# A change to a kernel

A Trainium2 kernel in raw Bass. Each change is traced through the code before it is run; then its result is given, and at the end why.

## The inputs

From the reference program:

~~~python
D_MODEL = 1024
BATCH = 1
SEQ = 512
DEPTH = 1
CHUNK = 64
BAND_PREV = 8
BAND = (BAND_PREV + 1) * CHUNK
REL_CLIP = 256
N_REL = REL_CLIP + CHUNK
W_A = D_MODEL // 2
HEAD_A = 64
H_A = W_A // HEAD_A
W_B = D_MODEL // 2
HEAD_B = 64
H_B = W_B // HEAD_B
DECAY_LORA = 64
A_LORA = 64
GATE_LORA = 128
D_FF = 4 * D_MODEL
ATT_COLS = 3 * W_A
RWKV_COLS = 3 * W_B + DECAY_LORA + A_LORA + GATE_LORA
GATE_COLS = 2 * D_MODEL
IN_COLS = ATT_COLS + RWKV_COLS + GATE_COLS
RMS_EPS = 1e-6
GN_EPS = HEAD_B * 1e-5
NEG_INF = -1e30
DEPTH_2 = 2
N_EVEN = (DEPTH_2 + 1) // 2
N_ODD = DEPTH_2 // 2
MIX_WIDTH = D_MODEL
HALF = MIX_WIDTH // 2
ML_HEADS = 4
ML_HD = HALF // ML_HEADS
ML_CHUNK = 64
FOX_HEADS = 8
FOX_HD = HALF // FOX_HEADS
FOX_QBLOCK = 128
SSM_HEADDIM = 64
SSM_HEADS = HALF // SSM_HEADDIM
SSM_GROUPS = 2
SSM_HPG = SSM_HEADS // SSM_GROUPS
SSM_STATE = 128
SSM_CONV = 4
SSM_CHUNK = 128
SSM_CONV_CH = HALF + 2 * SSM_GROUPS * SSM_STATE
POOL_WINDOWS = (2, 4, 8, 16)
FFN_CONV = 3
def setup_inputs(seed=0):
    out = dict(first_inputs(seed))
    for name, value in second_inputs(seed + 1).items():
        if name != "x":
            out[name + "_2"] = value
    return out
def setup_inputs(seed=0):
    import zlib
    import numpy as np
    out = dict(_drawn_inputs(seed))
    spreads = {}
    factors = {'ev_ml_norm_2': 8.0,
     'od_conv_b_2': 8.0,
     'od_d_skip_2': 8.0,
     'od_ssm_norm_2': 8.0,
     'od_pool_b_2': 8.0,
     'od_pool_scale_2': 2.824,
     'ffn_conv_b_2': 6.562}
    for name, (base, spread) in spreads.items():
        noise = np.random.default_rng([zlib.crc32(name.encode()), seed]).standard_normal(out[name].shape)
        drawn = base * np.exp(spread * noise) if base else spread * noise
        out[name] = __import__('jax').numpy.asarray(drawn.astype(out[name].dtype))
    for name, factor in factors.items():
        out[name] = (out[name] * factor).astype(out[name].dtype)
    return out
~~~

## The kernel

This version passes the check below. Parts that the changes do not touch are left out, as marked.

~~~python
from contextlib import ExitStack
import numpy as np
import concourse.bass as bass
from concourse import mybir
F32 = mybir.dt.float32
F32R = mybir.dt.float32r
BF16 = mybir.dt.bfloat16
I32 = mybir.dt.int32
ALU = mybir.AluOpType
ACT = mybir.ActivationFunctionType
AX_X = mybir.AxisListType.X
P = 128
T = 512
# ... lines 14 to 18 left out
HEADS = 8
HD = 64
# ... lines 21 to 23 left out
DIAG_PAD = 704
# ... lines 25 to 53 left out
VECTORS = [("pre_mix_g", 8), ("gate_bias", 16), ("shift_mu", 14), ("w0", 4), ("a0", 4), ("k_k", 4),
# ... lines 55 to 60 left out
CONSTANTS = [("ident", 128), ("same_head", 128), ("levels", HD * (LEVELS - 2)),
# ... lines 62 to 69 left out
    at, out = 0, {}
# ... lines 71 to 76 left out
        self.sem, self.base = sem, 0
    def at(self, n):
        return self.base + n
# ... lines 80 to 83 left out
        self.sem, self.n = sem, 0
# ... lines 85 to 88 left out
    def link(self, eng, ins):
        eng.wait_ge(self.sem, self.mark(ins))
UNIT_HALF = UNIT // 2
UNIT_HALVES = [slice(i * UNIT_HALF * P, (i + 1) * UNIT_HALF * P) for i in range(2)]
class Weights:
# ... lines 94 to 105 left out
    def free(self, ins, signal=None, n=0):
# ... lines 107 to 115 left out
    def load(self, sp, upto=None):
# ... lines 117 to 132 left out
    def round_half(self, act, scalar):
# ... lines 134 to 138 left out
        part = UNIT_HALVES[n]
# ... lines 140 to 162 left out
def network(nc, x_t, vectors, constants, rel_rev, stream, bias_line, bias_rows, gate_rows, out_t):
    n_units = stream.shape[0]
    ctx = ExitStack()
    with ctx:
        def sb(name, shape, dt=F32):
            return ctx.enter_context(nc.sbuf_tensor(name, shape, dt))
        def sem(name):
            return ctx.enter_context(nc.semaphore(name))
# ... lines 171 to 201 left out
        ps = ctx.enter_context(nc.psum_tensor("ps", [P, 8, T], F32))
# ... lines 203 to 205 left out
        def c(name, i=0, n=None, rows=P):
            a, m = con_cols[name]
            return con[0:rows, a + i:a + i + (m if n is None else n)]
        ident = c("ident")
        eps_of = {RMS_EPS: c("eps", 0, 1), LN_EPS: c("eps", 1, 1), GN_EPS: c("eps", 2, 1)}
        one = ones[:, 0:1]
        dve_chain = Chain(sem("dve_chain"))
# ... lines 213 to 241 left out
        zero_out = Signal(sem("zero_out"))
        zero_out2 = Signal(sem("zero_out2"))
# ... lines 244 to 254 left out
        V, S, TE, G = nc.vector, nc.scalar, nc.tensor, nc.gpsimd
        def bank(b, a=0, n=T, rows=slice(0, P)):
            return ps[rows, b, a:a + n]
        def tok(k, c0, n=P):
            return slice(c0 * P, c0 * P + n)
        def half(hh):
            return slice(HD * (hh % 2), HD * (hh % 2) + HD)
# ... lines 262 to 309 left out
        def product(pe, n_tiles, n_k, rhs, read, before=None, beside=None, prior=None, late=None):
# ... lines 311 to 403 left out
        def in_pairs(dve, first, second, alone=None, n=KD):
# ... lines 405 to 568 left out
        def ssm_norm():
# ... lines 570 to 576 left out
            def act(a):
# ... lines 578 to 581 left out
                for t in range(4):
                    a.wait_ge(norm_dve.sem, norm_dve.at(t + 3))
                    S.activation(ssm_split[:, 0, t, :], w[:, YS + t, :], ACT.Copy).then_inc(norm_high.sem, 1)
# ... lines 585 to 613 left out
        def split_rows(dve, rows, n, tile, j, rest, rounded, done=None):
            left, part = w[0:n, rest, :], w[0:n, rounded, 0:256].bitcast(BF16)
# ... lines 616 to 651 left out
        def stage_qkv():
# ... lines 653 to 658 left out
            def _(pe):
                def unit_blocks(m, k):
                    return (wts.split[:, m, h, k * P:(k + 1) * P] for h in range(2))
# ... lines 662 to 672 left out
                def part(m, first):
# ... lines 674 to 727 left out
            def _(act):
# ... lines 729 to 751 left out
                for m in range(AT_FIRST, N):
                    wts.round_high(act, S, m + SPLIT)
                    t = m - AT_FIRST
                    if t < KD:
                        act.wait_ge(norm_dve.sem, norm_dve.at(t + 3))
                        S.activation(xs[:, 0, t, :], w[:, SPARE[t % 2], :], ACT.Copy).then_inc(norm_high.sem, 1)
            @block.vector
            def _(dve):
# ... lines 760 to 774 left out
                V.tensor_copy(line[:, 0:REL_CLIP],
                              w[0:HEADS, 0, 0:1].to_broadcast([HEADS, REL_CLIP])).then_inc(dve_out.sem, 1)
# ... lines 777 to 820 left out
        def stage_band():
# ... lines 822 to 965 left out
            def _(act):
# ... lines 967 to 973 left out
                def copy(p):
                    if p >= 2:
                        act.wait_ge(pe_out2.sem, pe_out2.at(p - 1))
                    for hh in range(2):
                        act.wait_ge(pe_out.sem, pe_out.at(2 * p + hh + 1))
                        S.activation(pt[p % 2][hh][:, 0:width(p)], bank(TURN + hh, 0, width(p)),
                                     ACT.Copy).then_inc(act_out2.sem, 1)
# ... lines 981 to 1013 left out
        R, K, VV, CW, CG = 0, 8, 12, 16, 17
        AA, KK, GG, EE, AT, BO = 26, 30, 34, 38, 42, 46
        LW, CM = (18, 19, 22, 23), (20, 21, 24, 25)
        def stage_rwkv_in():
# ... lines 1018 to 1055 left out
            def keys(act, t):
                act.wait_ge(dve_out.sem, dve_out.at(t + 3))
                S.activation(w[:, KK + t, :], w[:, K + t, :], ACT.Identity, scale=v("k_k", t))
                S.activation(w[:, AT + t, :], w[:, K + t, :], ACT.Square, scale=v("k_k", t)).then_inc(act_out.sem, 1)
# ... lines 1060 to 1070 left out
            def exps(act, t):
# ... lines 1072 to 1080 left out
                S.activation(col[:, 32 + 4 * t:36 + 4 * t], cm[:, P - 1::P], ACT.Copy).then_inc(side_act.sem, 1)
# ... lines 1082 to 1191 left out
            act_out2.close(4)
            side_pe.close(PE_SPREAD)
# ... lines 1194 to 1200 stand in the diff
        def stage_rwkv_chunks():
            z = w[:, ZS, :]
# ... lines 1203 to 1211 stand in the diff
                return 3 if first else 3 - pe_token(g, ch)
# ... lines 1213 to 1219 stand in the diff
                eng.wait_ge(sig[g].sem, sig[g].at(ch * per + n))
            def wait_pe(eng, g, ch, n):
                wait(eng, pe_s, g, ch, n, PE_YZ)
            def wait_dve(eng, g, ch, n):
# ... lines 1224 to 1231 stand in the diff
                return w[rows, UT[g], 256 + i * HD:256 + (i + 1) * HD]
            def xx(g, i, rows):
                return w[rows, XX[g], i * HD:(i + 1) * HD]
            def four(ap):
                return ap.rearrange("p (a t) -> p a t", a=4)
            def wide(m, rows=P):
                return m.unsqueeze(1).to_broadcast([rows, 4, HD])
            def cols(ch):
# ... lines 1240 to 1251 stand in the diff
            GATE_BANK = 3
            FIRST_ROW = len(EARLY_GATES)
            HALF_K = KD // 2
            STAGED_IN = (0, 1, 1, 0)
# ... lines 1256 to 1269 stand in the diff
                        TE.matmul(out, high, xs[:, 0, k, :], start=(k == k0), stop=False)
                        yield
# ... lines 1272 to 1278 left out
                def token_major(g, ch):
                    if ch:
                        wait_act(pe, g, ch - 1, ACT_Y)
                    for j, src in enumerate((KK, K, VV)):
# ... lines 1283 to 1285 left out
                        for a in range(2):
                            ins = TE.transpose(bank(4 * g + j // 2, (j % 2) * 256 + a * P, P),
                                               w[:, src + 2 * g + a, cols(ch)], ident)
# ... lines 1289 to 1324 stand in the diff
                                moved_block(i, r)
                        for r in (UPPER, LOWER):
                            ins = turned_block(g, i, r)
                    ins.then_inc(pe_s[g].sem, 1)
# ... lines 1329 to 1335 stand in the diff
                    wait_act(pe, g, ch, ACT_T if l == 1 else act_level(l - 1))
                    if l == 1:
                        wait_dve(pe, g, ch, DVE_M)
                def level_x(l, g, ch):
                    ready_x(l, g, ch)
# ... lines 1341 to 1352 stand in the diff
                    wait_dve(pe, g, ch, dve_level(l, "x"))
                    for i in range(4):
                        for r in (UPPER, LOWER):
                            ins_t = t_block(l, g, i, r)
                        if i == 0:
                            ready_x(l_x, h, ch)
                        for r in (UPPER, LOWER):
                            ins_x = x_block(h, i, r)
                    ins_t.then_inc(pe_s[g].sem, 1)
                    ins_x.then_inc(pe_s[h].sem, 1)
                def level_u(l, g, ch):
                    wait_dve(pe, g, ch, dve_level(l, "x"))
                    for i in range(4):
# ... lines 1366 to 1432 stand in the diff
                        pe.wait_ge(ready_out.sem, ready_out.at(1))
                        pe.wait_ge(dve_out.sem, dve_out.at(-1))
# ... lines 1435 to 1443 left out
                    for g in range(2):
                        turn(g, ch)
                        for _ in range(AFTER_TURNS[g]):
# ... lines 1447 to 1499 stand in the diff
                    V.tensor_tensor(state(g), state(g), before, ALU.mult)
# ... lines 1501 to 1548 stand in the diff
                            add_u(l - 1)(1, ch)
# ... lines 1550 to 1567 stand in the diff
                    n = ap.shape[-1]
                    return S.activation(ap, ones[:, 0:n], ACT.Copy, scale=0.0)
                def token_major(g, ch):
                    wait_pe(act, g, ch, pe_token(g, ch))
                    S.activation(w[:, BK[g], :], bank(4 * g), ACT.Copy)
                    S.activation(w[:, VTOK, g * 256:(g + 1) * 256], bank(4 * g + 1, 0, 256),
                                 ACT.Copy).then_inc(act_s[g].sem, 1)
                def inverse(g, ch):
# ... lines 1576 to 1606 stand in the diff
                        act.wait_ge(norm_pool.sem, norm_pool.at(1))
                    elif ch == 3:
                        act.wait_ge(*row_done(FIRST_ROW))
                    act.wait_ge(tile_ready.sem, tile_ready.at(ch + 1))
# ... lines 1611 to 1634 stand in the diff
            def _(pool):
                def sum_halves(j):
                    pool.wait_ge(read_act.sem, read_act.at(2 * j + 2))
# ... lines 1638 to 1645 stand in the diff
                    sum_halves(j)
# ... lines 1647 to 1653 stand in the diff
                                 ).then_inc(row_done(FIRST_ROW + j)[0], 16)
# ... lines 1655 to 1657 left out
            zero_out.close(1)
            ready_out.close(2)
            side_pe.close(NT)
            zero_out2.close(1)
# ... lines 1662 to 1665 left out
        def stage_merge():
# ... lines 1667 to 1679 left out
            def part(a):
# ... lines 1681 to 1742 left out
            def _(act):
                def high_in(t):
                    S.activation(mix_split[:, 0, t, :], w[:, t, :], ACT.Copy).then_inc(norm_high.sem, 1)
# ... lines 1746 to 1835 left out
        def stage_linear(n_k, src, mode, out=None, sums=None, before=None, prior=tile_read, scaled=False,
# ... lines 1837 to 1871 left out
            def _(act):
# ... lines 1873 to 1875 left out
                for m in range(KD):
                    wts.round_high(act, S, (block0 + (m + 1) * n_k) // UNIT + SPLIT)
                    if m == 0 and scaled:
                        act.wait_ge(dve_out2.sem, dve_out2.at(1))
                        act.wait_ge(tile_read.sem, tile_read.at(1))
                        S.activation(first_high[:, 0, :], xt(0), ACT.Copy).then_inc(side_act.sem, 1)
# ... lines 1882 to 1945 left out
        def stage_relu2_up(before=None, prior=None):
# ... lines 1947 to 1970 left out
            def _(act):
# ... lines 1972 to 1978 left out
                for m in range(n_tiles):
# ... lines 1980 to 1986 left out
                    S.activation(hidden1[:, 0, m, :], w[:, SQ + m % 2, :], ACT.Copy).then_inc(high_out.sem, 1)
# ... lines 1988 to 2019 left out
        ROWS = 28
        ML_PARTS, FORGET_PARTS = ROWS + 4, ROWS + 5
# ... lines 2022 to 2025 left out
        def stage_even_in():
# ... lines 2027 to 2031 left out
            rows = ((0, 4, "ev_bi"), (4, 4, "ev_bf"), (8, 8, "ev_bff"))
            def row(i, n=8):
# ... lines 2034 to 2056 left out
            def gates_dve(dve, m):
# ... lines 2058 to 2061 left out
                elif m == 4:
# ... lines 2063 to 2065 left out
                    for j, n in ((1, 4), (2, 8)):
                        dve_chain.link(dve, V.tensor_scalar(row(j + 3, n), row(j, n), -1.0, None, ALU.mult))
                        V.tensor_tensor(row(j + 3, n), row(j, n), row(j + 3, n), ALU.max).then_inc(side_dve.sem, 1)
# ... lines 2069 to 2075 left out
                if m == 6:
                    V.tensor_tensor(row(0, 4), row(0, 4), row(1, 4), ALU.subtract).then_inc(side_dve.sem, 1)
# ... lines 2078 to 2080 left out
                elif m in (9, 13):
                    n, first, tile = {9: (8, ROWS + 3, FORGET_PARTS), 13: (4, ROWS, ML_PARTS)}[m]
# ... lines 2083 to 2139 left out
        def stage_even_mix():
# ... lines 2141 to 2157 left out
            def ml_steps(n):
                first = pair_steps(n_pairs - 1)
# ... lines 2160 to 2174 left out
            def own(i):
# ... lines 2176 to 2585 left out
        def stage_conv_ffn_up(layer):
# ... lines 2587 to 2617 left out
            def _(dve):
# ... lines 2619 to 2625 left out
                def join(j):
                    act_gate = w[:, y0 + 4 + j % 2, :]
                    value = w[:, y0 + 2 * j % 4, :]
                    dve.wait_ge(act_out2.sem, act_out2.at(j + 1))
                    dve_chain.link(dve, V.tensor_tensor(act_gate, act_gate, w[:, y0 + (2 * j + 1) % 4, :], ALU.mult))
                    V.tensor_tensor(value, act_gate, value, ALU.mult).then_inc(dve_out.sem, 1)
                    dve.wait_ge(high_out.sem, high_out.at(j + 1))
                    V.tensor_tensor(hidden2[:, 1, j, :], value, hidden2[:, 0, j, :].bitcast(F32),
                                    ALU.subtract).then_inc(low_out.sem, 1)
# ... lines 2635 to 2658 left out
        def stage_odd_in():
# ... lines 2660 to 2707 left out
            def dt_act(act, m):
# ... lines 2709 to 2713 left out
                elif m == 13:
                    act.wait_ge(side_dve.sem, side_dve.at(3))
                    S.activation(col[:, 64:104], bank(5, 32, 40), ACT.Exp).then_inc(falls_out.sem, 1)
                    for n, width in enumerate((T, 2 * P)):
                        act.wait_ge(keys_turned.sem, keys_turned.at(n + 1))
                        S.activation(w[:, BTOK + n, 0:width], bank(6 + n, 0, width), ACT.Copy).then_inc(keys_kept.sem, 1)
            def dt_dve(dve, m):
# ... lines 2721 to 2731 left out
                elif m == 9:
# ... lines 2733 to 2738 left out
                    V.tensor_tensor(drops.rearrange("p (a h) -> p a h", a=2),
                                    c("ident", 0, 8, rows=8).unsqueeze(1).to_broadcast([8, 2, 8]),
                                    drop.unsqueeze(2).to_broadcast([8, 2, 8]), ALU.mult).then_inc(side_dve.sem, 1)
# ... lines 2742 to 2789 left out
            def _(act):
# ... lines 2791 to 2807 left out
                for n, m in enumerate(ODD_ORDER):
# ... lines 2809 to 2811 left out
                    if m >= 12:
                        if n >= 2:
                            act.wait_ge(tile_read.sem, tile_read.at(n - 1))
                        S.activation(padded[0][:, 16:16 + T], bank(n % 4), ACT.Copy).then_inc(act_out.sem, 1)
# ... lines 2816 to 2880 left out
        def stage_ssd():
# ... lines 2882 to 2990 left out
            def _(act):
# ... lines 2992 to 3001 left out
                def high(t):
                    S.activation(pool_split[:, 0, t, :], w[:, PO + t, :], ACT.Copy).then_inc(norm_high.sem, 1)
# ... lines 3004 to 3010 left out
                S.activation(w[:, STATES[0], :], bank(STATE_BANKS[0]), ACT.Copy).then_inc(first_out.sem, 1)
# ... lines 3012 to 3133 left out
def blocks(m):
    k, n = m.shape
    return m.reshape(k // P, P, n // P, P).transpose(2, 0, 1, 3).reshape(-1, P, P)
def weight_stream(a):
# ... lines 3138 to 3146 left out
    up, down, half = a["w_up"][0], a["w_down"][0], FF1 // 2 * P
# ... lines 3148 to 3161 left out
def vector_array(a):
    cols, n = columns(VECTORS)
    out = np.zeros((P, n), np.float32)
    def put(name, m, rows=P):
        at, k = cols[name]
        out[0:rows, at:at + k] = m
# ... lines 3168 to 3199 left out
def constant_array():
    cols, n = columns(CONSTANTS)
    out = np.zeros((P, n), np.float32)
    i = np.arange(P)
    row, colm = i[:, None], i[None, :]
    def put(name, m):
        at, k = cols[name]
        out[:, at:at + k] = m
    put("ident", row == colm)
    put("same_head", row // HD == colm // HD)
    levels = []
    for l in range(LEVELS):
        s = 1 << l
        levels.append((row // (2 * s) == colm // (2 * s)) & (row % (2 * s) >= s) & (colm % (2 * s) < s))
# ... lines 3214 to 3220 stand in the diff
    put("inv_count", np.concatenate([1.0 / np.minimum(t + 1, win) for win in WINDOWS])[None])
    put("eps", np.array([[RMS_EPS, LN_EPS, GN_EPS]]))
    return out
def kernel(**inputs):
    import concourse.bacc as bacc
    from concourse.bass_utils import run_bass_kernel_spmd
    a = {k: np.asarray(m) for k, m in inputs.items()}
# ... lines 3228 to 3238 left out
    rows = nc.dram_tensor("bias_rows", (HEADS, P * (DIAG_PAD + 1)), F32, kind="Internal").ap()
# ... lines 3240 to 3244 left out
~~~

## The check

Each version is built for the chip and then run in the instruction-level simulator with its race detector on. The run must end, and the outputs must be finite and agree with the reference within bounds. A version can fail by a data race, a semaphore race, a deadlock, NaN or inf, wrong values, a read of memory that it has not written, or a refusal by the build. The simulator fills memory that was never written with NaN and refuses most reads of bytes that still belong to an earlier tile.

## Change 1, to the kernel above

~~~diff
--- before.py
+++ after.py
@@ -1194,7 +1194,7 @@
             side_act.close(ACT_EXP + 3)
             side_dve.close(4)
         N4 = (LW[0], LW[2])
-        UT, UF, XX, BK = (EE, EE + 3), (EE + 1, AA + 3), (EE + 2, AA + 2), (AA, AA + 1)
+        UT, XX, BK = (EE, EE + 3), (EE + 2, AA + 2), (AA, AA + 1)
         VTOK = CG
         ZS = CW
         LAST = LEVELS - 1
@@ -1203,9 +1203,10 @@
             pe_s = (pe_out, pe_out2)
             dve_s = (dve_out, dve_out2)
             act_s = (act_out, act_out2)
-            PE_TURN, PE_JOIN, PE_CROSS, PE_G, PE_SA, PE_YZ = 4, 20, 21, 22, 23, 24
-            DVE_U, DVE_M, DVE_JOIN, DVE_CROSS, DVE_Z = 1, 2, 13, 14, 15
-            ACT_TOK, ACT_T, ACT_UD, ACT_G, ACT_SA, ACT_I, ACT_Y = 1, 2, 8, 9, 10, 11, 12
+            TOP = LAST - 1
+            PE_TURN, PE_V, PE_G, PE_SA, PE_Z, PE_Y, PE_YZ = 4, 18, (20, 24), (21, 25), 22, 23, 26
+            DVE_U, DVE_M_ODD, DVE_M, DVE_ZA, DVE_Z = 1, 2, 3, 14, 15
+            ACT_TOK, ACT_T, ACT_G, ACT_SA, ACT_I, ACT_Y = 1, 2, (7, 9), (8, 10), 11, 12
             def pe_token(g, ch):
                 return 2 if (g, ch) == (0, 0) else 1
             def pe_pair(g, ch, first):
@@ -1213,7 +1214,7 @@
             def pe_level(l, part):
                 return 5 + 3 * (l - 1) + "xtu".index(part)
             def dve_level(l, part):
-                return 3 + 2 * (l - 1) + "xu".index(part)
+                return 4 + 2 * (l - 1) + "xu".index(part)
             def act_level(l):
                 return ACT_T + l
             def wait(eng, sig, g, ch, n, per):
@@ -1224,8 +1225,10 @@
                 wait(eng, dve_s, g, ch, n, DVE_Z)
             def wait_act(eng, g, ch, n):
                 wait(eng, act_s, g, ch, n, ACT_Y)
-            def n4(g, i, j, rows=slice(0, P), a=0, n=P):
-                return w[rows, N4[g] + i, j * P + a:j * P + a + n]
+            TO_R, TO_AT = 0, 1
+            def n4(g, i, left, right, r):
+                a = (i // 2) * 256 + (2 * left + right) * HD
+                return w[r, N4[g] + i % 2, a:a + HD]
             def tt(g, i, rows):
                 return w[rows, UT[g], i * HD:(i + 1) * HD]
             def uu(g, i, rows):
@@ -1240,12 +1243,10 @@
                 return slice(ch * P, (ch + 1) * P)
             def state(g):
                 return z[:, 2 * g * HD:2 * (g + 1) * HD].rearrange("p (a d) -> p a d", d=HD)
-            def uf(g, r, a):
-                return w[r, UF[g], :].rearrange("p (a t) -> p a t", a=4)[:, :, a:a + HD]
             UPPER, LOWER = half(0), half(1)
             UNITY = slice(256, 512)
-            MOVED_BANK = BONUS_BANK = 7
-            JOIN_OUT = (LOWER, UPPER)
+            MOVED_BANK, BONUS_BANK = 4, 7
+            HALVES = (UPPER, LOWER)
             def home(g, r):
                 return r if g == 0 else (LOWER if r == UPPER else UPPER)
             u0 = wts.block // UNIT
@@ -1256,14 +1257,13 @@
             AFTER_TURNS = (8, 4)
             def row_done(n):
                 return spilled[n % 4], 16 * (n // 4 + 1)
-            def twice(ap):
-                return ap.unsqueeze(1).to_broadcast([ap.shape[0], 2, HD])
-            def twice_out(r, b, a):
-                return ps[r, b, a:a + 2 * HD].rearrange("p (a d) -> p a d", a=2)
+            def by_bank(ap):
+                return ap.rearrange("p (a b t) -> p b a t", a=2, b=2)
             @block.tensor
             def _(pe):
                 def half_gate(ch):
                     out, k0 = bank(GATE_BANK), HALF_K * (ch % 2)
+                    wait_dve(pe, 0, ch, DVE_M_ODD)
                     for k in range(k0, k0 + HALF_K):
                         last = k == k0 + HALF_K - 1
                         high, low = wts.take(pe)
@@ -1289,36 +1289,40 @@
                     ins.then_inc(pe_s[g].sem, 1)
                 def pairs(first):
                     def step(g, ch):
-                        if first == 2:
-                            wait_act(pe, g, ch, ACT_TOK)
-                        elif ch:
+                        if ch and not first:
                             wait_act(pe, g, ch - 1, ACT_Y)
                             wait_dve(pe, g, ch - 1, DVE_Z)
-                        for j, (left, right) in enumerate(((KK, AT), (KK, R), (K, AT), (K, R))):
-                            for i in (first, first + 1):
-                                t, r = 2 * g + i // 2, half(i)
-                                ins = TE.matmul(bank(4 * g + (i + 2) % 4, j * P, P), w[r, left + t, cols(ch)],
-                                                w[r, right + t, cols(ch)], start=True, stop=True)
+                        for j, left in enumerate((KK, K)):
+                            for h, r in enumerate(HALVES):
+                                for i in (first, first + 1):
+                                    t, own = 2 * g + i // 2, half(i)
+                                    ins = TE.matmul(
+                                        ps[r, 4 * g + 2 + i % 2, (i // 2) * 256 + j * P:(i // 2) * 256 + (j + 1) * P
+                                           ].rearrange("p (a t) -> p a t", a=2),
+                                        w[own, left + t, ch * P + h * HD:ch * P + (h + 1) * HD],
+                                        w[own, R + t:AT + t + 1:AT - R, ch * P + h * HD:ch * P + (h + 1) * HD],
+                                        start=True, stop=True)
                         ins.then_inc(pe_s[g].sem, 1)
                     return step
                 def turned_block(g, i, r):
-                    return TE.matmul(ps[r, 4 * g + 2, i * HD:(i + 1) * HD], uu(g, i, r), c("ident64")[r, :],
+                    return TE.matmul(ps[r, 4 * g + 1, i * HD:(i + 1) * HD], uu(g, i, r), c("ident64")[r, :],
                                      start=(i == 0), stop=False, skip_group_check=True)
                 def moved_block(i, r):
                     TE.matmul(ps[home(1, r), MOVED_BANK, i * HD:(i + 1) * HD], c("ident64")[r, :], uu(1, i, r),
                               start=True, stop=True)
                 def x_block(g, i, r):
-                    return TE.matmul(ps[home(g, r), 4 * g + 1, i * HD:(i + 1) * HD], n4(g, i, 0, r, r.start, HD),
+                    return TE.matmul(ps[home(g, r), 4 * g, i * HD:(i + 1) * HD], n4(g, i, 0, TO_AT, r),
                                      tt(g, i, r), start=True, stop=True)
                 def t_block(l, g, i, r):
                     o = home(g, r)
-                    return TE.matmul(ps[r, 4 * g + 2, i * HD:(i + 1) * HD], uu(g, i, o), xx(g, i, o), start=False,
-                                     stop=(l == LAST - 1), skip_group_check=True)
+                    return TE.matmul(ps[r, 4 * g + 1, i * HD:(i + 1) * HD], uu(g, i, o), xx(g, i, o), start=False,
+                                     stop=(l == TOP - 1), skip_group_check=True)
                 def u_block(g, i, o):
-                    return TE.matmul(ps[o, 4 * g, i * HD:(i + 1) * HD], xx(g, i, o), uu(g, i, o), start=True,
+                    return TE.matmul(ps[o, 4 * g + 2, i * HD:(i + 1) * HD], xx(g, i, o), uu(g, i, o), start=True,
                                      stop=True)
                 def turn(g, ch):
                     wait_dve(pe, g, ch, DVE_U)
+                    wait_act(pe, g, ch, ACT_TOK)
                     for i in range(4):
                         if g == 1:
                             for r in (UPPER, LOWER):
@@ -1329,7 +1333,7 @@
                 def bonus(ch):
                     if ch == 0:
                         pe.wait_ge(dve_out3.sem, dve_out3.at(0))
-                    wait_act(pe, 1, ch, ACT_T)
+                    wait_dve(pe, 1, ch, DVE_M_ODD)
                     TE.matmul(bank(BONUS_BANK), c("same_head"), w[:, BO + ch, :], start=True, stop=True
                               ).then_inc(side_pe.sem, 1)
                 def ready_x(l, g, ch):
@@ -1341,12 +1345,6 @@
                     for i in range(4):
                         for r in (UPPER, LOWER):
                             ins = x_block(g, i, r)
-                    ins.then_inc(pe_s[g].sem, 1)
-                def level_t(l, g, ch):
-                    wait_dve(pe, g, ch, dve_level(l, "x"))
-                    for i in range(4):
-                        for r in (UPPER, LOWER):
-                            ins = t_block(l, g, i, r)
                     ins.then_inc(pe_s[g].sem, 1)
                 def level_t_x(l, g, l_x, ch):
                     h = 1 - g
@@ -1366,67 +1364,69 @@
                         for o in (UPPER, LOWER):
                             ins = u_block(g, i, o)
                     ins.then_inc(pe_s[g].sem, 1)
-                def join(g, ch):
-                    wait_act(pe, g, ch, act_level(LAST - 1))
-                    for i in range(4):
-                        ins = TE.matmul(twice_out(JOIN_OUT[g], 4 * g + 1, i * HD), n4(g, i, 0, UPPER, HD, HD),
-                                        twice(tt(g, i, UPPER)), start=True, stop=True)
-                    ins.then_inc(pe_s[g].sem, 1)
-                def cross(g, ch):
-                    wait_dve(pe, g, ch, DVE_JOIN)
-                    for i in range(4):
-                        ins = TE.matmul(twice_out(UPPER, 4 * g + 2, i * HD), xx(g, i, JOIN_OUT[g]),
-                                        twice(uu(g, i, JOIN_OUT[g])), start=True, stop=True)
-                    ins.then_inc(pe_s[g].sem, 1)
-                def values_of(g, i):
-                    return w[:, VTOK, g * 256 + i * HD:g * 256 + (i + 1) * HD]
+                def values_of(g, i, r):
+                    return w[r, VTOK, g * 256 + i * HD:g * 256 + (i + 1) * HD]
+                def keys_of(g, i, r):
+                    return w[r, BK[g], i * HD:(i + 1) * HD], w[r, BK[g], 256 + i * HD:256 + (i + 1) * HD]
+                def taken_of(g, i, r):
+                    return w[r, XX[g], 256 + i * HD:256 + (i + 1) * HD]
                 def state_of(g, i):
                     t, r = 2 * g + i // 2, half(i)
                     return t, r, z[r, t * HD:(t + 1) * HD]
-                def right_out(g, i):
-                    return twice_out(slice(0, P), 4 * g + (3, 0)[i % 2], (i // 2) * P)
-                def right_state(g, ch):
-                    wait_dve(pe, g, ch, dve_level(LAST - 1, "u"))
+                def right_out(g, i, h):
+                    return ps[home(g, HALVES[h]), 4 * g + i % 2, (i // 2) * HD:(i // 2 + 1) * HD]
+                def right_values(g, ch):
+                    wait_dve(pe, g, ch, dve_level(TOP, "x"))
                     for i in range(4):
-                        t, r, zt = state_of(g, i)
-                        TE.matmul(right_out(g, i), w[r, AT + t, cols(ch)], twice(zt), start=(i < 2), stop=False,
-                                  skip_group_check=True)
-                def right_values(g):
+                        for h, r in enumerate(HALVES):
+                            ins = TE.matmul(right_out(g, i, h), n4(g, i, 1, TO_AT, r), values_of(g, i, r),
+                                            start=(i < 2), stop=False, skip_group_check=True)
+                    ins.then_inc(pe_s[g].sem, 1)
+                def right_state(g, h, ch):
+                    wait_pe(pe, g, ch, PE_V)
+                    if h:
+                        wait_dve(pe, g, ch, DVE_ZA)
                     for i in range(4):
-                        ins = TE.matmul(right_out(g, i), n4(g, i, 2), twice(values_of(g, i)), start=False, stop=True,
-                                        skip_group_check=True)
+                        t, own, zt = state_of(g, i)
+                        ins = TE.matmul(right_out(g, i, h), w[own, AT + t, ch * P + h * HD:ch * P + (h + 1) * HD], zt,
+                                        start=False, stop=True, skip_group_check=True)
                     ins.then_inc(pe_s[g].sem, 1)
-                def solve(g, ch):
-                    wait_act(pe, g, ch, ACT_G)
-                    wait_dve(pe, g, ch, DVE_CROSS)
+                def solve(g, h, ch):
+                    wait_act(pe, g, ch, ACT_G[h])
+                    r = HALVES[h]
+                    o = home(g, r)
                     for i in range(4):
-                        ins = TE.matmul(twice_out(slice(0, P), 4 * g + 2, i * HD), w[:, UF[g], i * P:(i + 1) * P],
-                                        twice(w[:, XX[g], i * HD:(i + 1) * HD]), start=True, stop=True)
+                        ins = TE.matmul(ps[r, 4 * g + 3, i * HD:(i + 1) * HD], uu(g, i, o), xx(g, i, o), start=True,
+                                        stop=True)
                     ins.then_inc(pe_s[g].sem, 1)
-                def output_at(g, i):
-                    return bank(4 * g + 1, (i // 2) * P, P, half(i))
-                def output_state(g, ch):
-                    wait_dve(pe, g, ch, DVE_JOIN)
+                def output_at(g, i, h):
+                    return bank(4 * g + 2, (i // 2) * P + h * HD, HD, half(i))
+                def output_state(g, h, ch):
+                    if not h:
+                        wait_dve(pe, g, ch, dve_level(TOP, "u"))
                     for i in range(4):
-                        t, r, zt = state_of(g, i)
-                        TE.matmul(output_at(g, i), zt, w[r, R + t, cols(ch)], start=(i < 2), stop=False,
-                                  skip_group_check=True)
-                def output(g, ch):
-                    wait_act(pe, g, ch, ACT_SA)
-                    taken = [w[:, XX[g], 256 + i * HD:256 + (i + 1) * HD] for i in range(4)]
+                        t, own, zt = state_of(g, i)
+                        TE.matmul(output_at(g, i, h), zt, w[own, R + t, ch * P + h * HD:ch * P + (h + 1) * HD],
+                                  start=(h == 0 and i < 2), stop=False, skip_group_check=True)
+                def output(g, h, ch):
+                    wait_act(pe, g, ch, ACT_SA[h])
+                    r = HALVES[h]
                     for i in range(4):
-                        TE.matmul(output_at(g, i), taken[i], n4(g, i, 1), start=False, stop=False,
+                        TE.matmul(output_at(g, i, h), taken_of(g, i, r), n4(g, i, 0, TO_R, r), start=False, stop=False,
                                   skip_group_check=True)
                     for i in range(4):
-                        TE.matmul(output_at(g, i), values_of(g, i), n4(g, i, 3), start=False, stop=True,
-                                  skip_group_check=True)
-                    for first in (0, 2):
-                        zz = {i: bank(4 * g + 3, (i // 2) * HD, HD, half(i)) for i in (first, first + 1)}
-                        for i, out in zz.items():
-                            TE.matmul(out, w[:, BK[g], i * HD:(i + 1) * HD], taken[i], start=True, stop=False)
-                        for i, out in zz.items():
-                            ins = TE.matmul(out, w[:, BK[g], 256 + i * HD:256 + (i + 1) * HD], values_of(g, i),
-                                            start=False, stop=True)
+                        ins = TE.matmul(output_at(g, i, h), values_of(g, i, r), n4(g, i, 1, TO_R, r), start=False,
+                                        stop=True, skip_group_check=True)
+                    if not h:
+                        ins.then_inc(pe_s[g].sem, 1)
+                def next_state(g, h, ch):
+                    wait_act(pe, g, ch, ACT_SA[h])
+                    r = HALVES[h]
+                    for i in range(4):
+                        out = bank(4 * g + 3, 256 + (i // 2) * HD, HD, half(i))
+                        to_taken, to_values = keys_of(g, i, r)
+                        TE.matmul(out, to_taken, taken_of(g, i, r), start=True, stop=False)
+                        ins = TE.matmul(out, to_values, values_of(g, i, r), start=False, stop=True)
                     ins.then_inc(pe_s[g].sem, 1)
                 for ch in range(NT):
                     if ch == 0:
@@ -1447,53 +1447,48 @@
                             next(dense)
                     level_x(1, 0, ch)
                     bonus(ch)
-                    for l in range(1, LAST):
+                    for l in range(1, TOP):
                         level_t_x(l, 0, l, ch)
                         level_u(l, 0, ch)
-                        if l < LAST - 1:
+                        if l < TOP - 1:
                             level_t_x(l, 1, l + 1, ch)
                             level_u(l, 1, ch)
-                    level_t(LAST - 1, 1, ch)
-                    join(0, ch)
-                    level_u(LAST - 1, 1, ch)
-                    join(1, ch)
+                    level_t_x(TOP - 1, 1, TOP, ch)
+                    level_u(TOP - 1, 1, ch)
+                    level_x(TOP, 1, ch)
+                    for g in range(2):
+                        right_values(g, ch)
+                        level_u(TOP, g, ch)
+                        right_state(g, 0, ch)
                     pe.wait_ge(read_act.sem, read_act.at(ch + 1))
                     for g in range(2):
-                        right_state(g, ch)
+                        output_state(g, 0, ch)
+                        solve(g, 0, ch)
                     for g in range(2):
-                        output_state(g, ch)
-                        cross(g, ch)
+                        next_state(g, 0, ch)
+                        output(g, 0, ch)
                     for g in range(2):
-                        right_values(g)
+                        right_state(g, 1, ch)
+                        wait_pe(pe, g, ch, PE_Y)
+                        output_state(g, 1, ch)
                     for g in range(2):
-                        solve(g, ch)
+                        solve(g, 1, ch)
                     for g in range(2):
-                        output(g, ch)
+                        output(g, 1, ch)
+                        next_state(g, 1, ch)
             @block.vector
             def _(dve):
-                def masked(first):
-                    def step(g, ch):
-                        wait_pe(dve, g, ch, pe_pair(g, ch, first))
-                        for i in (first, first + 1):
-                            ins = V.copy_predicated(w[:, N4[g] + i, :], c("mask4").bitcast(I32),
-                                                    bank(4 * g + (i + 2) % 4))
-                        if first:
-                            ins.then_inc(dve_s[g].sem, 1)
-                    return step
-                def unit_blocks(first):
-                    def step(g, ch):
-                        wait_pe(dve, g, ch, pe_pair(g, ch, first))
-                        if ch and not first:
-                            wait_act(dve, g, ch - 1, ACT_I)
-                        b = 4 * g + (first + 2) % 4
-                        for r in (UPPER, LOWER):
-                            ins = V.copy_predicated(four(w[r, UT[g], UNITY])[:, first:first + 2, :],
-                                                    c("level0_t")[r, :].bitcast(I32).unsqueeze(1).to_broadcast(
-                                                        [HD, 2, HD]),
-                                                    ps[r, b:b + 2, r.start:r.start + HD])
-                        if first:
-                            ins.then_inc(dve_s[g].sem, 1)
-                    return step
+                def masked(g, b, ch):
+                    V.copy_predicated(w[:, N4[g] + b, :], c("mask4").bitcast(I32),
+                                      bank(4 * g + 2 + b)).then_inc(dve_s[g].sem, 1)
+                def unit_blocks(g, ch):
+                    wait_pe(dve, g, ch, pe_pair(g, ch, 2))
+                    if ch:
+                        wait_act(dve, g, ch - 1, ACT_I)
+                    blocks = ps[:, 4 * g + 2:4 * g + 4, :].rearrange("p b (a j) -> p b a j", a=2)
+                    V.copy_predicated(by_bank(w[:, UT[g], UNITY]),
+                                      c("level0_t").bitcast(I32).unsqueeze(1).unsqueeze(1).to_broadcast([P, 2, 2, HD]),
+                                      blocks[:, :, :, HD:2 * HD]).then_inc(dve_s[g].sem, 1)
                 def decay_state(g, ch):
                     at = 16 + 8 * g + ch
                     before = col[:, at:at + 5:4].unsqueeze(2).to_broadcast([P, 2, HD])
@@ -1501,48 +1496,40 @@
                 def mask_x(l):
                     def step(g, ch):
                         wait_pe(dve, g, ch, pe_level(l, "x"))
-                        V.tensor_tensor(four(w[:, XX[g], 0:256]), four(bank(4 * g + 1, 0, 256)),
+                        V.tensor_tensor(four(w[:, XX[g], 0:256]), four(bank(4 * g, 0, 256)),
                                         wide(c("levels", (l - 1) * HD, HD)), ALU.mult).then_inc(dve_s[g].sem, 1)
                     return step
                 def add_u(l):
                     def step(g, ch):
                         wait_pe(dve, g, ch, pe_level(l, "u"))
-                        V.tensor_tensor(w[:, UT[g], UNITY], w[:, UT[g], UNITY], bank(4 * g, 0, 256),
+                        V.tensor_tensor(w[:, UT[g], UNITY], w[:, UT[g], UNITY], bank(4 * g + 2, 0, 256),
                                         ALU.add).then_inc(dve_s[g].sem, 1)
                     return step
                 def add_bonus(ch):
                     dve.wait_ge(side_pe.sem, side_pe.at(ch + 1))
                     V.tensor_tensor(w[:, BO + ch, :], bank(BONUS_BANK), w[:, VV + ch, :], ALU.mult)
-                def join(g, ch):
-                    wait_pe(dve, g, ch, PE_JOIN)
-                    o = JOIN_OUT[g]
-                    V.tensor_copy(w[o, XX[g], 0:256], ps[o, 4 * g + 1, 0:256]).then_inc(dve_s[g].sem, 1)
-                def cross(g, ch):
-                    wait_pe(dve, g, ch, PE_CROSS)
-                    V.tensor_copy(uf(g, UPPER, HD), four(ps[UPPER, 4 * g + 2, 0:256])).then_inc(dve_s[g].sem, 1)
-                def next_state(g, ch):
+                def add_state(g, h, ch):
                     zt = state(g)
+                    new = bank(4 * g + 3, 256, P).rearrange("p (a d) -> p a d", d=HD)
+                    if not h:
+                        wait_pe(dve, g, ch, PE_Z)
+                        V.tensor_tensor(zt, zt, new, ALU.add).then_inc(dve_s[g].sem, 1)
+                        return
                     at = 32 + 8 * g + ch
                     after = col[:, at:at + 5:4].unsqueeze(2).to_broadcast([P, 2, HD])
                     wait_pe(dve, g, ch, PE_YZ)
-                    dve_chain.link(dve, V.tensor_tensor(
-                        zt, zt, bank(4 * g + 3, 0, P).rearrange("p (a d) -> p a d", d=HD), ALU.add))
+                    dve_chain.link(dve, V.tensor_tensor(zt, zt, new, ALU.add))
                     V.tensor_tensor(zt, zt, after, ALU.mult).then_inc(dve_s[g].sem, 1)
                 for g in range(2):
                     dve_chain.link(dve, V.tensor_copy(four(w[:, UT[g], UNITY]), wide(c("ident64"))))
                 for ch in range(NT):
-                    if ch == 0:
-                        dve.wait_ge(zero_out.sem, zero_out.at(1))
-                    unit_blocks(0)(0, ch)
-                    masked(0)(0, ch)
-                    unit_blocks(2)(0, ch)
-                    if ch == 0:
-                        dve.wait_ge(zero_out2.sem, zero_out2.at(1))
-                    masked(0)(1, ch)
-                    unit_blocks(0)(1, ch)
-                    unit_blocks(2)(1, ch)
-                    masked(2)(0, ch)
-                    masked(2)(1, ch)
+                    for g in range(2):
+                        unit_blocks(g, ch)
+                        if ch == 0:
+                            zero = (zero_out, zero_out2)[g]
+                            dve.wait_ge(zero.sem, zero.at(1))
+                        for b in (1, 0):
+                            masked(g, b, ch)
                     for l in range(1, LAST):
                         mask_x(l)(0, ch)
                         if l > 1:
@@ -1550,18 +1537,16 @@
                         mask_x(l)(1, ch)
                         if l == 2:
                             add_bonus(ch)
-                        if l > LAST - 3:
-                            g = l - (LAST - 2)
+                        if TOP - 3 < l < TOP:
+                            g = l - (TOP - 2)
                             if ch:
                                 wait_dve(dve, g, ch - 1, DVE_Z)
                             decay_state(g, ch)
                         add_u(l)(0, ch)
-                    join(0, ch)
-                    add_u(LAST - 1)(1, ch)
-                    join(1, ch)
-                    for step in (cross, next_state):
+                    add_u(TOP)(1, ch)
+                    for h in range(2):
                         for g in range(2):
-                            step(g, ch)
+                            add_state(g, h, ch)
             @block.scalar
             def _(act):
                 def zero(ap):
@@ -1576,31 +1561,25 @@
                     wait_pe(act, g, ch, PE_TURN)
                     if g == 1:
                         S.activation(w[:, UT[g], UNITY], bank(MOVED_BANK, 0, 256), ACT.Copy)
-                    S.activation(w[:, UT[g], 0:256], bank(4 * g + 2, 0, 256), ACT.Copy).then_inc(act_s[g].sem, 1)
+                    S.activation(w[:, UT[g], 0:256], bank(4 * g + 1, 0, 256), ACT.Copy).then_inc(act_s[g].sem, 1)
                 def level_t(l, g, ch):
                     wait_pe(act, g, ch, pe_level(l, "t"))
-                    S.activation(w[:, UT[g], 0:256], bank(4 * g + 2, 0, 256), ACT.Copy).then_inc(act_s[g].sem, 1)
-                def diagonal(g, ch):
-                    wait_dve(act, g, ch, dve_level(LAST - 1, "u"))
-                    for r in (UPPER, LOWER):
-                        ins = S.activation(uf(g, r, r.start), four(w[home(g, r), UT[g], UNITY]), ACT.Copy)
-                    ins.then_inc(act_s[g].sem, 1)
-                def right_side(g, ch):
-                    wait_pe(act, g, ch, PE_G)
-                    out = w[:, XX[g], 0:256].rearrange("p (a b d) -> p a b d", a=2, b=2)
-                    for b in range(2):
-                        ins = S.activation(out[:, :, b, :], bank(4 * g + (3, 0)[b], 0, 2 * P).rearrange(
-                            "p (a d) -> p a d", d=P)[:, :, 0:HD], ACT.Copy)
-                    ins.then_inc(act_s[g].sem, 1)
-                def taken_up(g, ch):
-                    wait_pe(act, g, ch, PE_SA)
-                    S.activation(w[:, XX[g], 256:512], bank(4 * g + 2, 0, 256), ACT.Copy).then_inc(act_s[g].sem, 1)
+                    S.activation(w[:, UT[g], 0:256], bank(4 * g + 1, 0, 256), ACT.Copy).then_inc(act_s[g].sem, 1)
+                def right_side(g, h, ch):
+                    wait_pe(act, g, ch, PE_G[h])
+                    o = home(g, HALVES[h])
+                    S.activation(by_bank(w[o, XX[g], 0:256]), ps[o, 4 * g:4 * g + 2, 0:P].rearrange(
+                        "p b (a d) -> p b a d", a=2), ACT.Copy).then_inc(act_s[g].sem, 1)
+                def taken_up(g, h, ch):
+                    wait_pe(act, g, ch, PE_SA[h])
+                    r = HALVES[h]
+                    S.activation(w[r, XX[g], 256:512], ps[r, 4 * g + 3, 0:256], ACT.Copy).then_inc(act_s[g].sem, 1)
                 def unity(g, ch):
                     S.activation(four(w[:, UT[g], UNITY]), wide(c("ident64")), ACT.Copy).then_inc(act_s[g].sem, 1)
                 def output(g, ch):
                     wait_pe(act, g, ch, PE_YZ)
                     S.activation(w[:, YB + 2 * g:YB + 2 * g + 2, cols(ch)],
-                                 bank(4 * g + 1, 0, 256).rearrange("p (a t) -> p a t", a=2),
+                                 bank(4 * g + 2, 0, 256).rearrange("p (a t) -> p a t", a=2),
                                  ACT.Copy).then_inc(act_s[g].sem, 1)
                 def stage_half(ch):
                     if ch == 2:
@@ -1611,24 +1590,25 @@
                     S.activation(staged[:, STAGED_IN[ch], :], bank(GATE_BANK), ACT.Copy).then_inc(read_act.sem, 1)
                 act.wait_ge(ready_out.sem, ready_out.at(1))
                 zero(z[:, 0:256])
-                for i in range(4):
-                    ins = zero(w[:, N4[0] + i, :])
+                for b in range(2):
+                    ins = zero(w[:, N4[0] + b, :])
                 ins.then_inc(zero_out.sem, 1)
                 for ch in range(NT):
                     token_major(0, ch)
                     token_major(1, ch)
-                    if ch == 0:
-                        for g in range(2):
-                            zero(w[:, UF[g], :])
                     for g in range(2):
                         inverse(g, ch)
                     stage_half(ch)
-                    for l in range(1, LAST):
+                    for l in range(1, TOP):
                         for g in range(2):
                             level_t(l, g, ch)
                         if ch < 2 and l < 3:
                             wts.round_half(act, S)
-                    for step in (diagonal, right_side, taken_up, unity, output):
+                    for h in range(2):
+                        for step in (right_side, taken_up):
+                            for g in range(2):
+                                step(g, h, ch)
+                    for step in (unity, output):
                         for g in range(2):
                             step(g, ch)
             @block.gpsimd
@@ -1638,8 +1618,8 @@
                     G.tensor_tensor(staged[:, j, :], staged[:, 0, :], staged[:, 1, :], ALU.add
                                     ).then_inc(norm_pool.sem, 1)
                 pool.wait_ge(ready_out.sem, ready_out.at(2))
-                for i in range(4):
-                    ins = G.memset(w[:, N4[1] + i, :], 0.0)
+                for b in range(2):
+                    ins = G.memset(w[:, N4[1] + b, :], 0.0)
                 ins.then_inc(zero_out2.sem, 1)
                 for j in range(2):
                     wts.subtract_low(pool, G, u0 + j + SPLIT)
@@ -1647,7 +1627,7 @@
             @block.sync
             def _(sp):
                 for j in range(2):
-                    wait_dve(sp, 1, j, DVE_JOIN)
+                    wait_dve(sp, 1, j, dve_level(TOP, "u"))
                     wts.load(sp, u0 + j + SPLIT + RING)
                     sp.wait_ge(norm_pool.sem, norm_pool.at(j + 1))
                     sp.dma_start(gate_rows[FIRST_ROW + j], staged[:, j, :]
@@ -3214,7 +3194,7 @@
     put("levels", np.concatenate([np.tile(m[:HD, :HD], (2, 1)) for m in levels[1:LEVELS - 1]], axis=1))
     put("level0_t", np.tile(levels[0][:HD, :HD].T, (2, 1)))
     put("ident64", row % HD == np.arange(HD)[None])
-    put("mask4", np.concatenate([row < colm, row <= colm, row < colm, row <= colm], axis=1))
+    put("mask4", np.tile(np.concatenate([row % HD <= colm[:, :HD], row % HD < colm[:, :HD]], axis=1), (1, 4)))
     put("diag_qk", np.where(colm > row, NEG, 0.0))
     put("diag_st", np.where(colm < row, NEG, 0.0))
     t = np.arange(16)
~~~

### Trace

1. Hunks in order.
   - UF is dropped, which frees tiles EE+1 and AA+3.
   - The PE, DVE and ACT count constants change. PE_YZ goes from 24 to 26; DVE_Z stays 15 and ACT_Y stays 12.
   - `dve_level` shifts by one.
   - `n4` is re-indexed onto two tiles per group.
   - MOVED_BANK goes from 7 to 4.
   - `half_gate` gains a DVE wait on bank 3.
   - `pairs` writes banks 4g+2 and 4g+3 by 64-token halves.
   - turned/T blocks move to bank 4g+1, X to 4g, U to 4g+2.
   - join and cross give way to per-half right_values, right_state, solve, output and next_state.
   - The DVE, ACT, Pool and SP streams follow, and `mask4` is rebuilt.

2. Do the PE counts match? `levels[1:LEVELS - 1]` fills HD*(LEVELS-2) columns. The old PE_JOIN=20 after 4+3*(LAST-1) gives LAST=6, so TOP=5.
   - Group 0: turn 4; x,t,u of l=1 are 5,6,7; l=4 are 14,15,16; x of l=5, from `level_t_x(TOP - 1, 1, TOP, ch)`, is 17.
   - right_values 18=PE_V, level_u(5) 19=pe_level(5,"u"), right_state(0) 20, solve(0) 21, next_state(0) 22, output(0) 23, right_state(1) 24, solve(1) 25, next_state(1) 26. output(1) does not increment (`if not h`).
   - Group 1 gets x5 from `level_x(TOP, 1, ch)`, also 17. Every constant agrees.

3. DVE and ACT counts.
   - DVE: unit_blocks 1, masked b=1 2, b=0 3, levels 4..13 (x5 is 12, u5 is 13), add_state 14 and 15.
   - ACT: 1, 2, level_t l=1..4 3..6, then G0 7, SA0 8, G1 9, SA1 10, unity 11, output 12.
   - Both agree. The signal closes in the omitted lines 1662 to 1665 cannot be read.

4. Do the pair layout, mask and `n4` agree?
   - For t=3, `w[own, R + t:AT + t + 1:AT - R, ...]` is 3:46:42, tiles 3 and 45, so a=0 is R and a=1 is AT. The step is 42*512=21504 elements, under the 32768 that the Trainium skill reports as failing the 16-bit step field (SBUF page).
   - Output columns are (i//2)*256+j*128+a*64, and `n4` reads (i//2)*256+(2*left+right)*64 in tile i%2: identical.
   - `mask4` repeats [row%64<=col, row%64<col], matching R then AT. Its width stays 512.
   - `masked` reads all 512 columns of all rows, and the four i, two j and two halves fill them.

5. `unit_blocks`: source `[:, :, :, HD:2 * HD]` is KK against AT, ordered (bank b, a). `by_bank` orders the destination b then a, with i=2a+b. Each operand has three free dimensions; the mask broadcasts to [P,2,2,64]. There is one PSUM tensor input, so the VectorE limit holds. The identity it edits comes from the initial copy or from ACT `unity`, awaited by ACT_I.

6. Bank reuse at the chunk's start.
   - Pairs i even use row tile UPPER and bank 4g+2; i odd use LOWER and 4g+3, so two row tiles never share a bank.
   - `pairs(0)` waits ACT_Y and DVE_Z of the previous chunk, which end the output and state reads. Dropping the ACT_TOK wait is harmless, as token banks are 4g and 4g+1.
   - Turned blocks write 4g+1, and moved blocks bank 4; `wait_act(pe, g, ch, ACT_TOK)` covers both ACT copies.
   - Gate bank 3 waits DVE_M_ODD of group 0, after both DVE reads of bank 3. Bonus bank 7 waits the same mark of group 1.

7. Middle trip, l=3. X(3) overwrites 4g after `ready_x` waits act_level(2), itself behind t(2), behind mask_x(2). The first X of group 1 lands on MOVED_BANK 4 after ACT_T, which follows the moved copy. U writes 4g+2 after a mask_x that follows M. The DVE order mask_x(l)(1), add_u(l)(1), mask_x(l+1)(1) frees U before its next write.

8. Could the last level deadlock? PE: x5(0), u4(1), x5(1), right_values(0), u5(0), right_state(0,0), right_values(1). DVE at l=5: mask_x(0), add_u(4)(1), mask_x(1), add_u(5)(0); then add_u(5)(1). Each wait finds its producer earlier, in another queue or in its own. ACT's first right_side needs only PE 20, and `read_act` comes from stage_half, before level_t. No cycle appears.

9. right_values and right_state. Bank 4g+i%2 is free: x5 has been masked, and T's last copy precedes x5 by `ready_x`. `start=(i < 2)` clears each bank once per output half, and i=2,3 fall on clear bits and overwrite, as the PSUM page describes. The values row tile is r while the state row tile is half(i), so both can reach one bank and quadrant; `wait_pe(pe, g, ch, PE_V)` separates them. `right_state(g, 1)` adds on bits that h=0 did not clear, being in the other quadrants.

10. Is the state current? decay_state runs at l=3 for g=0 and l=4 for g=1, before mask_x(5), which right_values waits on. add_state(0) waits PE_Z, after right_state(0) and output_state(0) read z. right_state(1) waits DVE_ZA, and output_state(1) follows it on the same queue. The half-0 contribution is added to z between the two scalings, so the second half sees it through z; only add_state(1) applies `after`. This is the same product as the old cross-half blocks.

11. solve: `uu(g,i,o)` and `xx(g,i,o)` share rows. ACT right_side fills exactly those XX rows after PE 20, later than level_u(5)'s read of XX. `output_state(g, 0, ch)` precedes solve and waits dve_level(TOP,"u"), so U is complete. Bank 4g+3 held the gate or bonus: the first is closed by the `read_act` wait, the second by mask_x(5) following add_bonus on the in-order VectorE.

12. Output bank 4g+2. The clear happens once, at h=0 and i<2, for both partition halves; h=1 columns are still clear and overwrite first. output(0) uses row tile UPPER for both output halves, after state products from both row tiles; ACT_SA[0] follows solve(0), which follows output_state(0). output_state(1) has `wait_pe(pe, g, ch, PE_Y)`, and output(1) waits ACT_SA[1]. All changes of row tile within one quadrant are fenced.

13. State bank 4g+3, columns 256 to 383. next_state(0) starts after taken_up(0) has read columns 0 to 255; clearing bits leaves the data, and solve(0)'s groups there are finished, so it loses nothing. Each start/accumulate pair finishes before the next start in its quadrant. solve(1) could collide with DVE's add_state(0) read, but its ACT_G[1] depends on right_state(1), which waited DVE_ZA. next_state(1) follows ACT_SA[1].

14. Zeroing: only tiles 18,19 and 22,23 are read now, and `range(2)` zeroes them before `masked`. taken columns of XX are written by half before that half is read. `unity` runs after taken_up(1) of both groups, hence after the last read of U. SP's wait stays 13, which is now dve_level(5,"u").

15. Nothing printed fails. The riskiest access is solve(1) overwriting bank 4g+3 while DVE may still be reading half 0's state, and `wait_dve(pe, g, ch, DVE_ZA)` closes it. Row-tile sharing in 4g+2 comes next, closed by PE_Y. The remaining doubt lies in unprinted lines and access-pattern legality. The forecast is a pass.

Verdict before the run: it passes the check (chance of passing: 84 in 100).

### Result

The version passed the check.

## Why change 1 passed

A near version failed with a data race:

~~~text
PsumBankConflict: PSUM bank conflict (core 0): PE WRITE(ps) and the earlier PE WRITE(ps) both use PSUM bank 2, partitions 64-95, and nothing orders them: the earlier instruction is PE instruction #1515 and engine PE is only synchronized with PE instructions through #1511. PSUM collision: two Tensor Engine matmuls from different row tiles (stationary operands at SBUF partitions 64 and 0, tiling mode 64x64) write the same PSUM bank quadrant (partitions 64-127 and 64-127) without ordering. The PE array runs different row tiles of one tiling mode concurrently; on trn2 this is NRT error 1004 (PSUM_COLLISION) at 4 or more fp32 columns per matmul and silently wrong sums at 1-2 columns.
[cut]
~~~

From that version to this one:

~~~diff
--- before.py
+++ after.py
@@ -1393,6 +1393,4 @@
                     ins.then_inc(pe_s[g].sem, 1)
                 def solve(g, h, ch):
-                    if not h:
-                        wait_dve(pe, g, ch, dve_level(TOP, "u"))
                     wait_act(pe, g, ch, ACT_G[h])
                     r = HALVES[h]
@@ -1405,4 +1403,6 @@
                     return bank(4 * g + 2, (i // 2) * P + h * HD, HD, half(i))
                 def output_state(g, h, ch):
+                    if not h:
+                        wait_dve(pe, g, ch, dve_level(TOP, "u"))
                     for i in range(4):
                         t, own, zt = state_of(g, i)
@@ -1463,6 +1463,6 @@
                     pe.wait_ge(read_act.sem, read_act.at(ch + 1))
                     for g in range(2):
+                        output_state(g, 0, ch)
                         solve(g, 0, ch)
-                        output_state(g, 0, ch)
                     for g in range(2):
                         next_state(g, 0, ch)
~~~

The tight spot is bank `4 * g + 2`. `output_state(g, 0, ch)` writes it from the row tile of `half(i)`, so odd `i` uses SBUF partitions 64 on, into PSUM 64-127. `output(g, 0, ch)` then takes its operands from `HALVES[0]`, partitions 0-63, for the same output halves. Different row tiles may not write one bank and quadrant at once. The message and the Trainium skill's PSUM page state this.

Here `output_state(g, 0, ch)` is issued before `solve(g, 0, ch)`. The TensorE page says matmuls complete in program order, so `solve`'s increment also covers the state products. ACT's `taken_up` waits for `PE_SA[0]`, and `output` waits for `wait_act(pe, g, ch, ACT_SA[h])`.

The near version issued `solve` first, so the same wait left `output_state` uncovered. Its message fits: bank 2 is group 0, and partitions 64 and 0 are the two row tiles. PE is synchronized through #1511, while #1515 is the earlier write. That is four matmuls further, likely `i = 3` of `output_state`, with the later write likely in `output(0, 0, ch)`. The moved `dve_level(TOP, "u")` wait keeps `output_state` behind the DVE read of the last U product in that bank.

On a chip. No chip run of this version is shown, and a pass in the simulator leaves that open.

The trace in hindsight. Step 12 decided it: "ACT_SA[0] follows solve(0), which follows output_state(0)" is exactly the order the near version lacked.

Step 15 ranks solve(1) on bank 4g+3 as riskiest and credits PE_Y for sharing in 4g+2. PE_Y guards `output_state(g, 1, ch)` after `output(g, 0, ch)`; the pair that failed nearby is guarded by ACT_SA[0], which step 15 leaves out.

Recounted: PE 26, DVE 15 and ACT 12 per chunk all agree. The signal closes of step 3 stand in left-out lines; the pass settles them, and the access-pattern doubt, for the build and simulator only.

To carry over. When matmuls from different row tiles accumulate into one PSUM bank and quadrant and a wait is to order them, check that the later group's wait descends from an increment on the earlier group's last matmul or on a later matmul; swapping two PE steps can lose that cover with no wait count changed.
